# A change to a kernel

A Trainium2 kernel in raw Bass. Each change is traced through the code before it is run; then its result is given, and at the end why.

## The inputs

From the reference program:

~~~python
D_MODEL = 1024
BATCH = 1
SEQ = 256
DEPTH = 2
HEAD_DIM = 64
HGRN_WIDTH = D_MODEL // 4
HGRN_HEADS = HGRN_WIDTH // HEAD_DIM
HGRN_KEY_DIM = HEAD_DIM
HGRN_VAL_DIM = HEAD_DIM
HGRN_KEY_WIDTH = HGRN_HEADS * HGRN_KEY_DIM
HGRN_CHUNK = 64
ATTN_WIDTH = 3 * D_MODEL // 8
ATTN_HEADS = ATTN_WIDTH // HEAD_DIM
DILATED_PAIRS = ((128, 1), (512, 4), (2048, 16))
ATTN_BLOCK = 128
NUM_BUCKETS = 32
MAX_DISTANCE = 2048
SSM_WIDTH = D_MODEL - HGRN_WIDTH - ATTN_WIDTH
SSM_HEADS = SSM_WIDTH // HEAD_DIM
SSM_GROUPS = 2
SSM_STATE = 128
SSM_CONV = 4
SSM_CHUNK = 64
SSM_CONV_CH = SSM_WIDTH + 2 * SSM_GROUPS * SSM_STATE
MIX_WIDTH = HGRN_WIDTH + ATTN_WIDTH + SSM_WIDTH
IN_SIZES = (HGRN_KEY_WIDTH, HGRN_KEY_WIDTH, HGRN_WIDTH, HGRN_WIDTH, ATTN_WIDTH, ATTN_WIDTH, ATTN_WIDTH, SSM_WIDTH, SSM_CONV_CH, SSM_HEADS)
IN_COLS = 2 * HGRN_KEY_WIDTH + 2 * HGRN_WIDTH + 3 * ATTN_WIDTH + SSM_WIDTH + SSM_CONV_CH + SSM_HEADS
PEER_HEADS = 8
PEER_NKEYS = 128
PEER_DKEY = 128
def setup_inputs(seed=0):
    out = dict(first_inputs(seed))
    for name, value in second_inputs(seed + 1).items():
        if name != "x":
            out[name + "_2"] = value
    return out
def setup_inputs(seed=0):
    import zlib
    import numpy as np
    out = dict(_drawn_inputs(seed))
    spreads = {}
    factors = {'hgrn_norm_w': 6.446,
     'q_norm_w': 8.0,
     'k_norm_w': 8.0,
     'rel_bias': 3.554,
     'ssm_d': 5.503,
     'ssm_norm_w': 3.073,
     'ffn_norm_w': 8.0,
     'peer_w_query': 2.682,
     'peer_sub_keys': 2.692,
     'peer_down': 2.978,
     'peer_up': 2.681,
     'norm_mix_2': 4.598,
     'norm_ffn_2': 2.954,
     'norm_final_2': 8.21,
     'rg_conv_b_2': 3.059,
     'rg_b_a_2': 29.031,
     'rg_b_x_2': 22.028,
     'nsa_b_gate_2': 64.0,
     'nsa_pe_k_2': 64.0,
     'nsa_pe_v_2': 64.0}
    for name, (base, spread) in spreads.items():
        noise = np.random.default_rng([zlib.crc32(name.encode()), seed]).standard_normal(out[name].shape)
        drawn = base * np.exp(spread * noise) if base else spread * noise
        out[name] = jnp.asarray(drawn.astype(out[name].dtype))
    for name, factor in factors.items():
        out[name] = (out[name] * factor).astype(out[name].dtype)
    return out
~~~

## The kernel

This version passes the check below. Parts that the changes do not touch are left out, as marked.

~~~python
from contextlib import ExitStack
import numpy as np
import concourse.bass as bass
from concourse import mybir
F32 = mybir.dt.float32
U32 = mybir.dt.uint32
U8 = mybir.dt.uint8
ALU = mybir.AluOpType
ACT = mybir.ActivationFunctionType
AX = mybir.AxisListType
P = 128
T = 256
TT = T // P
D = 1024
# ... lines 15 to 27 left out
NKEYS = 128
# ... lines 29 to 42 left out
GT0, GT1, GT2 = 192, 160, 152
HALF = NKEYS // 2
GROUP = 4
GROUPS = DT_TOK // GROUP
TILES0, TILES1, TILES2 = 64, 32, 8
TILES = TILES0 + TILES1 + TILES2
GBUF = 4
CUT = tuple(HALF + 3 + 31 * n // 20 for n in range(GROUPS))
LATE_TILES = range(HALF, NKEYS, 2)
# ... lines 52 to 58 left out
LATE_ROWS_AT = 48
LATE_ROWS_PAIR = 70
PAIRS = NKEYS
# ... lines 62 to 69 left out
def group_of(j):
    return 0 if j < TILES0 else 1 if j < TILES0 + TILES1 else 2
# ... lines 72 to 93 left out
def program(nc, I, out):
    ctx = ExitStack()
    with ctx:
# ... lines 97 to 116 left out
        fold = sb("fold_parts", [P, 64 + 32 + 32])
# ... lines 118 to 122 left out
        bank = [ctx.enter_context(nc.psum_tensor(f"bank{i}", [P, 512], F32)) for i in range(8)]
# ... lines 124 to 181 left out
        at4 = Places(HALF * DT_TOK)
# ... lines 183 to 191 left out
        ACC, GX = at4(3, D), at4(2, D)
# ... lines 193 to 196 left out
        at4 = Places(NKEYS * DT_TOK + 2 * 2 * D)
        QT = at4(PH, T)
        at5 = Places(2 * TT * D)
        YG, RG_Y, XR, RG_R, RG_I, RG_T, RG_V, RG_A = (at5(KD, T) for _ in range(8))
        rt = at5(8, 8)
        at6 = Places(2 * TT * D)
        Q8 = at6(KD, T)
        KS = at6(NG, T)
        KW = at6(NG, NC + T + NC)
        VS = at6(2, TT, NG, HD + 1)
        GATE = at6(TT, 48)
        GV = at6(NH, 6)
        SB = at6(3, 798)
        CM = at6(2, 6, HD)
        PTN = at6(2, 1024)
        OA = at6(TT, D)
        HID = at6(2, 2, 30)
        CBIAS = at6(4)
        VC = at6(4, HD + 1)
        assert at5.at <= 24576 and at6.at <= 24576
        at6 = Places(24576)
        ZC = at6(2, 3, T)
        dcon = at6(798)
        valid = at6(TT)
        W2 = at6(2, HD)
        ncol = at6(16)
        nrow = at6(48 + D)
        scratch = ring[:, 2 * SLOT:3 * SLOT]
        IT = scratch[:, 0:3 * DT_TOK].rearrange("p (w t) -> p w t", t=DT_TOK)
        OH1 = scratch[:, 456:1992].rearrange("p (s t n) -> p s t n", s=3, n=P)
        OH2 = scratch[:, 1992:3528].rearrange("p (s t n) -> p s t n", s=3, n=P)
        LATE = scratch[:, 3528:3984].rearrange("p (s t) -> p s t", s=3)
        act_g = scratch[:, 768:1280].rearrange("p (s n) -> p s n", n=T)
        act_c = scratch[:, 1280:2304].rearrange("p (s n) -> p s n", n=T)
        SST = stat[:, 0:24]
        HST = stat[:, 160:184]
        YST = stat[:, 184:196]
        front_names = (
            "norm_squares norm_mean norm_root norm_scaled norm_turned norm_hidden "
            "proj_done proj_out_act proj_out_dve out_added "
            "toeplitz_loaded sel_loaded "
            "gate_exp forget_ready log_forget hgrn_taken ssm_taken mix_part level_exponent level_decay level_qk level_scores level_kept "
            "hgrn_product hgrn_mean hgrn_root hgrn_silu "
            "qk_mean qk_root qk_normed qk_turned qk_T att_scores att_negmax att_probs att_turned "
            "att_PT att_product "
            "conv_done xbc_act dt_bent dt_exp a_exp cum_done small_turned group_scores "
            "xs_turned xs_ready cum_rows decay_exponent decay_ready decayed_scores ssm_product z_silu ssm_mean ssm_root "
            "mix_turned mix_T key_scores scores_copied"
        ).split()
        stream_names = "step_loaded0 step_loaded1 step_loaded2 step_loaded3 step_used hidden_ready stream_added dve_chain".split()
        peer_names = (
            "gate_bent gate_exp_ready choice_ready choice_turned choice_T "
# ... lines 249 to 254 stand in the diff
            "cmp_hidden cmp_bias cmp_biased cmp_act cmp_out cmp_copied nsa_scores nsa_biased nsa_negmax nsa_probs "
            "nsa_turned nsa_PT nsa_product nsa_copied nsa_gates nsa_loaded final_out"
        ).split()
        names = front_names + stream_names + peer_names + mlp_names + late_names
        S = {n: ctx.enter_context(nc.semaphore(n)) for n in names}
        block_loaded = [ctx.enter_context(nc.semaphore(f"block_loaded{i}")) for i in range(SLOTS)]
        cols_loaded = ctx.enter_context(nc.semaphore("cols_loaded"))
        params_loaded = ctx.enter_context(nc.semaphore("params_loaded"))
        zeros_ready = ctx.enter_context(nc.semaphore("zeros_ready"))
        first_loaded = ctx.enter_context(nc.semaphore("first_loaded"))
        const_loaded = ctx.enter_context(nc.semaphore("const_loaded"))
        bias_product = ctx.enter_context(nc.semaphore("bias_product"))
        masks_ready = ctx.enter_context(nc.semaphore("masks_ready"))
        bounds_exp = ctx.enter_context(nc.semaphore("bounds_exp"))
        bounds_done = ctx.enter_context(nc.semaphore("bounds_done"))
        bias_ready = ctx.enter_context(nc.semaphore("bias_ready"))
        bias_stored = ctx.enter_context(nc.semaphore("bias_stored"))
        section_done = ctx.enter_context(nc.semaphore("section_done"))
        section_open = ctx.enter_context(nc.semaphore("section_open"))
        section_passed = ctx.enter_context(nc.semaphore("section_passed"))
        pack_moved = ctx.enter_context(nc.semaphore("pack_moved"))
        pair_loaded = [ctx.enter_context(nc.semaphore(f"pair_loaded{i}")) for i in range(GBUF)]
        out_stored = ctx.enter_context(nc.semaphore("out_stored"))
        toep_dram = nc.dram_tensor("distance_bias_scratch", (AH, 384), F32, kind="Internal").ap()
        block = ctx.enter_context(nc.Block())
        def section_end(eng, n):
            eng.drain().then_inc(section_done, 1)
            eng.wait_ge(section_open, n + 1)
            eng.sem_inc(section_passed, 1)
        @block.sync
        def _(sp):
            def block(n, b, load):
                s = slot_of(n, b)
                sp.dma_start(ring[:, s * SLOT:(s + 1) * SLOT], load(b)).then_inc(block_loaded[s], 16)
            def dense(n, load, loaded=SLOTS):
                for b in range(loaded, SECTION_BLOCKS[n]):
                    if b >= SLOTS:
                        sp.wait_ge(S["proj_done"], 2 * (b - SLOTS + 1) + 2 * (b == HYBRID_BLOCKS - 1))
                    block(n, b, load)
            def clear(group):
                for name in group:
                    sp.sem_clear(S[name])
            def mixer_loads():
                sp.dma_start(TOEP, bass.AP(tensor=toep_dram.tensor, offset=0, ap=[[1, P], [384, AH], [1, T]])).then_inc(
                    S["toeplitz_loaded"], 16)
                sp.dma_start(sel[0:SH, :, :], I["c_sel"]).then_inc(S["sel_loaded"], 16)
            def stream(n, steps, load, ahead=None):
                sp.wait_ge(S["proj_done"], 2 * SECTION_BLOCKS[n])
                for r in range(RING):
                    sp.dma_start(ring[:, r * 2048:(r + 1) * 2048], load(r)).then_inc(S[f"step_loaded{r}"], 16)
                if ahead:
                    sp.wait_ge(S["hidden_ready"], 1)
                    sp.wait_ge(S["hidden_act"], 1)
                    sp.wait_ge(S["hidden_gated"], 1)
                    clear(front_names)
                with sp.Fori(1, steps // RING) as it:
                    for r in range(RING):
                        sp.wait_ge(S["step_used"], it * RING + (r - RING + 1))
                        sp.dma_start(ring[:, r * 2048:(r + 1) * 2048], load(it * RING + r)).then_inc(
                            S[f"step_loaded{r}"], 16)
                if ahead:
                    for b in range(SLOTS):
                        sp.wait_ge(S["step_used"], steps - 2 if b == 0 else steps + 3)
                        block(n + 1, b, ahead)
            def peer(l, load, ahead):
                last_in_slot = {slot_of(l, b): b for b in range(HYBRID_BLOCKS)}
                for i in range(PAIRS):
                    r = buffer_of(l, i)
                    if i < RING:
                        sp.wait_ge(S["proj_done"], 2 * last_in_slot[r // 2] + 2)
                    elif i < PAIRS // 2 + RING:
                        sp.wait_ge(S["hidden_ready"], 2 * (i - RING + 1))
                    else:
                        sp.wait_ge(S["step_used"], i - RING + 1 - PAIRS // 2)
                    sp.dma_start(ring[:, r * 2048:(r + 1) * 2048], load(i)).then_inc(S[f"step_loaded{r}"], 16)
                    if i == PAIRS // 2 + 16:
                        sp.wait_ge(S["hidden_kept"], kept(NKEYS - 1))
                        sp.wait_ge(S["gated"], GROUPS)
# ... lines 333 to 338 stand in the diff
                    if b:
                        sp.wait_ge(S["step_used"], PAIRS // 2 - 4 + 2 * b)
                    block(l + 1, b, ahead)
            def section_clear(n, group):
                sp.wait_ge(section_done, n * 4 + 4)
                sp.sem_inc(section_passed, 1)
                clear(group)
                sp.drain().then_inc(section_open, 1)
            hybrid_block = [lambda b: I["dense_h"][0, b], lambda b: I["dense_h"][1, b]]
            sp.dma_start(X[:], I["x"].rearrange("b (t p) d -> p (b t) d", p=P)).then_inc(first_loaded, 16)
            sp.dma_start(ident[:], I["c_ident"]).then_inc(first_loaded, 16)
            block(0, 0, hybrid_block[0])
            for dst, name in ((lball, "lower_bounds_in"), (arena[:, 30300:31324].rearrange("p (l t) -> p l t", t=P), "c_masks"),
                              (causal, "c_causal"), (anti, "c_anti"), (iota, "c_iota")):
                sp.dma_start(dst[:], I[name]).then_inc(const_loaded, 16)
            sp.dma_start(arena[0:NUM_BUCKETS + 1, 31600:31600 + AH], I["rel_bias_aug"]).then_inc(const_loaded, 16)
            sp.dma_start(arena[0:NUM_BUCKETS + 1, 31700:31700 + 384], I["c_bucket"]).then_inc(const_loaded, 16)
            block(0, 1, hybrid_block[0])
            block(0, 2, hybrid_block[0])
            sp.wait_ge(bias_ready, 1)
            sp.dma_start(toep_dram, arena[0:AH, 32200:32200 + 384]).then_inc(bias_stored, 16)
            sp.wait_ge(bias_stored, 16)
            rg_block = lambda b: I["dense_rg"][b]
            nsa_block = lambda b: I["dense_nsa"][b]
# ... lines 363 to 369 stand in the diff
            section_clear(1, stream_names)
            for dst, name in ((ncol, "cols_nsa"), (nrow, "rows_nsa"), (ZC[:, :, 2, 0:32], "pe_nsa"), (W2[0:64], "w2_nsa"), (dcon, "c_distance"),
                              (valid, "c_valid")):
                src = I[name].partition_broadcast(P) if name == "rows_nsa" else I[name]
                sp.dma_start(dst, src).then_inc(S["nsa_loaded"], 16)
            dense(2, rg_block)
            stream(2, STEPS_MLP, lambda i: I["mlp"][0, i], nsa_block)
            section_clear(2, stream_names + mlp_names)
            dense(3, nsa_block)
            stream(3, STEPS_MLP, lambda i: I["mlp"][1, i])
            y = out["y"].rearrange("b (t p) d -> p (b t) d", p=P)
            for tt in range(TT):
                sp.wait_ge(S["final_out"], tt + 1)
                sp.dma_start(y[:, tt, :], XN[:, tt, :]).then_inc(out_stored, 16)
            sp.wait_ge(out_stored, 16 * TT)
        @block.tensor
        def _(pe):
            mm = nc.tensor.matmul
            section = [0]
            def turn(o, i, n=P):
                return nc.tensor.transpose(o, i, ident[0:n, 0:n])
            def norm(count):
                for _ in range(16):
                    mm(bank[1][:, 0:P], ident[:], ident[:], start=True, stop=True)
                for tt in range(TT):
                    pe.wait_ge(S["norm_scaled"], count * TT + tt + 1)
                    for kq in range(2):
                        for k in range(4):
                            last = turn(bank[tt * 2 + kq][:, k * P:(k + 1) * P],
                                        XN[:, tt, (kq * 4 + k) * P:(kq * 4 + k + 1) * P])
                        last.then_inc(S["norm_turned"], 1)
            def turn_rows(src, turned):
                for tt in range(TT):
                    for kq in range(2):
                        for k in range(4):
                            last = turn(bank[tt * 2 + kq][:, k * P:(k + 1) * P],
                                        src[:, tt, (kq * 4 + k) * P:(kq * 4 + k + 1) * P])
                        last.then_inc(turned, 1)
            def blk(b):
                s = slot_of(section[0], b)
                pe.wait_ge(block_loaded[s], 16 * loads_until(section[0], b))
                if b >= 2:
                    pe.wait_ge(S["proj_out_act"], b - 1)
                    pe.wait_ge(S["proj_out_dve"], b - 1)
                return ring[:, s * SLOT:(s + 1) * SLOT].rearrange("p (k n) -> p k n", k=KD)
            def rows(b, src, n=512, between={}):
                w = blk(b)
                for tt in range(TT):
                    for k in range(KD):
                        last = mm(bank[4 + 2 * (b % 2) + tt][:, 0:n], src[:, k, tt * P:(tt + 1) * P], w[:, k, 0:n],
                                  start=k == 0, stop=k == KD - 1)
                        if k < KD - 1 and (tt, k) in between:
# ... lines 422 to 442 left out
            def columns(b, tiles=4, small=0, between={}):
                w = blk(b)
                for j in range(tiles + bool(small)):
                    m = P if j < tiles else small
# ... lines 447 to 453 left out
            def stream(steps):
                outs = [bank[4 + o] for o in range(4)]
                def up(i, r):
# ... lines 457 to 460 left out
                    last.then_inc(S["hidden_ready"], 1)
# ... lines 462 to 484 left out
            def hybrid(l):
# ... lines 486 to 601 left out
                columns(2, tiles=3, small=SH, between={(1, 3): lambda: level(1), (2, 0): lambda: level(2), (2, 3): lambda: level(3),
# ... lines 603 to 679 left out
                pe.wait_ge(S["hidden_kept"], 2)
                for k in range(KD):
                    for rep in range(2):
                        mm(bank[4 + k // 4][64 * rep:64 * rep + 64, (k % 4) * P:(k % 4 + 1) * P], HT[:, k, GT0:T], ident[:],
                           start=True, stop=True)
                    for rep in range(4):
                        last = mm(bank[6 + k // 4][32 * rep:32 * rep + 32, (k % 4) * P:(k % 4 + 1) * P], HT[:, k, GT1:GT0], ident[:],
                                  start=True, stop=True)
                last.then_inc(S["pair_rows"], 1)
                peer(l)
            def peer(l):
                def hidden(s):
                    i, r = s // 2, buffer_of(l, s // 2)
                    pe.wait_ge(S[f"step_loaded{r}"], 16 * (i // RING + 1))
                    pe.wait_ge(S["hidden_kept"], kept(s - 3) if s >= 3 else 2)
                    w = ring[:, r * 2048 + (s % 2) * 1024:r * 2048 + (s % 2 + 1) * 1024]
                    for k in range(KD):
                        last = mm(bank[s % 3][:, 0:DT_TOK], w[:, k * P:(k + 1) * P], HT[:, k, 0:DT_TOK],
                                  start=k == 0, stop=k == KD - 1)
                    last.then_inc(S["hidden_ready"], 1)
                def gates(n):
                    pe.wait_ge(S["onehots_ready"], GROUP * (n + 1))
                    if n >= 5:
                        pe.wait_ge(S["gated"], n - 4)
                    for j in range(GROUP):
                        last = mm(bank[3 + n % 5][:, j * P:(j + 1) * P], OH1[:, n % 3, j, :], OH2[:, n % 3, j, :],
                                  start=True, stop=True)
                    last.then_inc(S["gates_product"], 1)
                def back(s):
                    i = NKEYS // 2 + s // 2
                    r = buffer_of(l, i)
                    pe.wait_ge(S[f"step_loaded{r}"], 16 * (i // RING + 1))
                    w = ring[:, r * 2048 + (s % 2) * 1024:r * 2048 + (s % 2 + 1) * 1024]
                    for k in range(KD):
                        last = mm(bank[4 + k // 2][:, (k % 2) * DT_TOK:(k % 2 + 1) * DT_TOK], w[:, k * P:(k + 1) * P], HACT[:, s, :],
                                  start=s == 0 and k % 2 == 0, stop=s == NKEYS - 1, skip_group_check=True)
                    if s % 2:
                        last.then_inc(S["step_used"], 1)
                    return last
                for s in range(CHOICE_AT):
                    hidden(s)
                pe.wait_ge(S["choice_ready"], 6)
                for w, src in enumerate((N1, N2, TS)):
                    turn(bank[3 + w][:, 0:P], src[:, 0, :, :].rearrange("p a b -> p (a b)"))
                    turn(bank[3 + w][:, P:DT_TOK], src[0:DT_TOK - P, 1, :, :].rearrange("p a b -> p (a b)"),
                         DT_TOK - P).then_inc(S["choice_turned"], 1)
                for s in range(CHOICE_AT, HALF):
                    hidden(s)
                for s in range(HALF, NKEYS):
                    hidden(s)
                    for n in range(GROUPS):
                        if CUT[n] == s:
                            gates(n)
                pe.wait_ge(S["gated"], GROUPS)
                pe.wait_ge(S["hidden_kept"], kept(CUT[-1] + 2))
                for s in range(NKEYS):
                    if s > CUT[0]:
                        pe.wait_ge(S["late_gated"], s - CUT[0])
                    back(s)
                    if s == LATE_ROWS_AT:
                        for k in range(KD):
# ... lines 741 to 746 stand in the diff
                            last = mm(bank[2 + q][:], pick8[0:TILES2, :], GX[0:TILES2, 0, q * 512:(q + 1) * 512], start=True, stop=True)
                        last.then_inc(S["pair_rows"], 1)
                pe.wait_ge(S["step_used"], PAIRS // 2)
# ... lines 750 to 756 stand in the diff
                for k in range(KD):
                    last = turn(bank[k // 4][:, (k % 4) * P:(k % 4 + 1) * P], OT[:, k, 0:P])
                last.then_inc(S["back_turned"], 1)
                for k in range(KD):
                    last = turn(bank[2 + k // 4][0:DT_TOK - P, (k % 4) * P:(k % 4 + 1) * P], OT[:, k, P:DT_TOK])
                last.then_inc(S["back_turned"], 1)
            for l in range(DEPTH):
                section[0] = l
                hybrid(l)
                section_end(pe, l)
            section[0] = DEPTH
            norm(0)
            pe.wait_ge(S["norm_hidden"], 4)
            for b in range(3):
                columns(b)
            w = blk(3)
            for n in range(4):
                pe.wait_ge(S["conv_done"], n + 1)
                for j in range(2):
                    c = 2 * n + j
                    if c >= 4:
                        pe.wait_ge(S["rg_gate_act"], 2 * (c - 3))
                    for g in range(2):
                        for k in range(2):
                            last = mm(bank[c % 4][:, g * T:(g + 1) * T],
                                      w[:, 2 * n + k, g * 256 + j * P:g * 256 + (j + 1) * P], XR[:, 2 * n + k, :],
                                      start=k == 0, stop=k == 1)
                    last.then_inc(S["rg_gates"], 1)
            pe.wait_ge(S["rg_gates"], KD)
            pe.sem_inc(S["proj_done"], 2)
            columns(4)
            out_halves(5, RG_Y, S["rg_state"])
            norm(1)
            pe.wait_ge(S["norm_hidden"], 8)
            stream(STEPS_MLP)
            section_end(pe, DEPTH)
            section[0] = DEPTH + 1
            norm(0)
            pe.wait_ge(S["norm_hidden"], 4)
            for b in range(3):
                columns(b)
            for b in (3, 4):
                w = blk(b)
                for tt in range(TT):
                    for k in range(KD):
                        mm(bank[b - 3][:, tt * 256:(tt + 1) * 256], HT[:, k, tt * P:(tt + 1) * P], w[:, k, 256:512],
                           start=k == 0, stop=k == KD - 1)
                for g in range(NG):
                    for half in range(2):
                        for k in range(KD):
                            last = mm(bank[4 + 2 * (b % 2) + g // 2][64 * half:64 * half + 64, (g % 2) * T:(g % 2 + 1) * T],
                                      w[:, k, g * HD:(g + 1) * HD], HT[:, k, :], start=k == 0, stop=k == KD - 1)
# ... lines 809 to 890 left out
        def _(pool):
            for l in range(DEPTH):
                pool.wait_ge(S["pack_ready"], 1)
                for h in range(2):
                    pool.dma_start(picked[64 * h:64 * h + 64, :, 0:TILES0],
                                   pack[GT0 - P:P, :, h * TILES0:(h + 1) * TILES0]).then_inc(pack_moved, 16)
                pool.wait_ge(pack_moved, 16 * (22 * l + 2))
                for j in range(TILES):
                    if j == GBUF:
                        for h in range(4):
                            pool.dma_start(picked[32 * h:32 * h + 32, :, TILES0:TILES0 + TILES1],
                                           pack[GT1 - P:GT0 - P, :, h * TILES1:(h + 1) * TILES1]).then_inc(pack_moved, 16)
                    if GBUF < j <= GBUF + 16:
                        h = j - GBUF - 1
                        pool.dma_start(picked[8 * h:8 * h + 8, :, TILES0 + TILES1:TILES],
                                       pack[GT2 - P:GT1 - P, :, h * TILES2:(h + 1) * TILES2]).then_inc(pack_moved, 16)
                    if j == TILES0:
                        pool.wait_ge(pack_moved, 16 * (22 * l + 22))
                    if j >= GBUF:
                        pool.wait_ge(S["pair_added"], j - GBUF + 1)
# ... lines 911 to 916 left out
        def _(act):
# ... lines 918 to 938 left out
            def hybrid(l):
# ... lines 940 to 1006 left out
                      bank[tt * 4 + m % 4][:].rearrange("p (h n) -> p h n", h=4), ACT.Copy).then_inc(S["scores_copied"], 1)
                act.wait_ge(S["scores_copied"], 8)
                act.sem_inc(S["hidden_kept"], 2)
                act.wait_ge(S["pair_rows"], 1)
                for q in range(4):
                    A(GX[:, q // 2, (q % 2) * 512:(q % 2 + 1) * 512], bank[4 + q][:], ACT.Copy).then_inc(S["pair_rows"], 1)
                def hidden(s):
                    g = gated_before(s)
                    act.wait_ge(S["hidden_ready"], s + 1)
                    if g:
                        if s - 3 > CUT[0]:
                            act.wait_ge(S["late_gated"], s - 3 - CUT[0])
                        A(LATE[:, s % 3, 0:g], bank[s % 3][:, 0:g], ACT.Gelu_apprx_tanh).then_inc(S["hidden_kept"], 1)
                    if g < DT_TOK:
                        A(HACT[:, s, g:DT_TOK], bank[s % 3][:, g:DT_TOK], ACT.Gelu_apprx_tanh).then_inc(S["hidden_kept"], 1)
                def gates_ahead(n):
                    act.wait_ge(S["gated"], n + 1)
                    A(HACT[:, CUT[n] + 1:NKEYS, GROUP * n:GROUP * (n + 1)],
                      bank[3 + n % 5][:].rearrange("p (t n) -> p n t", t=GROUP)[:, CUT[n] + 1:NKEYS, :], ACT.Copy).then_inc(
                          S["hidden_kept"], 1)
                def weigh_onehots(n):
                    act.wait_ge(S["onehots_equal"], 2 * (n + 1))
                    for j in range(GROUP):
                        A(OH2[:, n % 3, j, :], OH2[:, n % 3, j, :], ACT.Copy,
                          scale=IT[:, 2, GROUP * n + j:GROUP * n + j + 1]).then_inc(S["onehots_ready"], 1)
                def pair(j):
                    act.wait_ge(S["pair_dot"], j + 1)
                    u = j % 6
                    A(cpair[:, u:u + 1], adot[:, u:u + 1], ACT.Gelu_apprx_tanh).then_inc(S["pair_act"], 1)
                    act.wait_ge(S["pair_act"], j + 1)
                    A(cpair[:, u:u + 1], cpair[:, u:u + 1], ACT.Copy, scale=picked[:, 1, j:j + 1]).then_inc(S["pair_weight"], 1)
                j = 0
                for s in range(HALF):
                    if s in EXP_AT:
                        n = EXP_AT.index(s)
                        act.wait_ge(S["gate_bent"], n + 1)
                        A(CAND[:, ROUTE_ORDER[n], :, 0:16], TS[:, ROUTE_ORDER[n], :, :], ACT.Exp).then_inc(S["gate_exp_ready"], 1)
                    if s in EARLY_PAIR_AT:
                        pair(j)
                        j += 1
                    if s == CHOICE_AT:
                        for w in range(3):
                            act.wait_ge(S["choice_turned"], w + 1)
                            A(IT[:, w, :], bank[3 + w][:, 0:DT_TOK], ACT.Copy).then_inc(S["choice_T"], 1)
                    hidden(s)
                act.wait_ge(S["routing_done"], 1)
                for s in range(HALF, NKEYS):
                    hidden(s)
                    for n in range(GROUPS):
                        if CUT[n] == s - 1:
                            gates_ahead(n)
                    if s < HALF + 3:
                        weigh_onehots(s - HALF)
# ... lines 1060 to 1066 stand in the diff
                    if j == LATE_ROWS_PAIR:
                        act.wait_ge(S["pair_rows"], 6)
                        for q in range(2):
                            A(GX[0:TILES2, 0, q * 512:(q + 1) * 512], bank[2 + q][0:TILES2, :], ACT.Copy).then_inc(S["pair_rows"], 1)
                    if j == LATE_ROWS_PAIR + 14:
                        act.wait_ge(S["pair_rows"], 9)
                        for q in range(2):
                            A(GX[:, 0, q * 512:(q + 1) * 512], bank[2 + q][:], ACT.Copy).then_inc(S["pair_rows"], 1)
                    pair(j)
                    j += 1
                act.wait_ge(S["down_done"], 1)
                for q in range(2):
                    A(OT[:, 2 * q:2 * q + 2, :].rearrange("p a b -> p (a b)"), bank[4 + q][:, 0:2 * DT_TOK], ACT.Copy).then_inc(
                        S["down_copied"], 1)
            def stream_act(steps, func):
                with act.Fori(0, steps // RING) as it:
                    for r in range(RING):
                        act.wait_ge(S["hidden_ready"], it * RING + (r + 1))
                        A(act_g[:, r % 2, :], bank[r % 2][:, 0:T], func).then_inc(S["hidden_act"], 1)
            for l in range(DEPTH):
                hybrid(l)
                section_end(act, l)
            norm(0)
            act.wait_ge(S["dt_bent"], 1)
            A(rt[:, 1, :], rt[:, 0, :], ACT.Exp).then_inc(S["dt_exp"], 1)
            act.sem_inc(S["proj_out_act"], 2)
            def gelu_half(b, tiles):
                for half in range(2):
                    act.wait_ge(S["proj_done"], 2 * b + 1 + half)
                    last = A(YG[:, tiles + 2 * half:tiles + 2 * half + 2, :].rearrange("p a b -> p (a b)"),
                             bank[4 + 2 * (b % 2) + half][:], ACT.Gelu_apprx_tanh)
                last.then_inc(S["proj_out_act"], 1)
            gelu_half(2, 0)
            act.wait_ge(S["rg_half"], 1)
            for c in range(KD):
                act.wait_ge(S["rg_gates"], c + 1)
                for g, dst in enumerate((RG_R, RG_I)):
                    A(dst[:, c, :], bank[c % 4][:, g * T:(g + 1) * T], ACT.Sigmoid,
                      bias=rcol[:, 56 + 8 * g + c:57 + 8 * g + c]).then_inc(S["rg_gate_act"], 1)
                act.wait_ge(S["rg_gate_act"], 2 * c + 2)
                A(RG_T[:, c, :], RG_R[:, c, :], ACT.Tanh, scale=rt[:, 7, c:c + 1]).then_inc(S["rg_tanh"], 1)
            act.sem_inc(S["proj_out_act"], 1)
            for q in range(2):
                act.wait_ge(S["rg_root_in"], q + 1)
                A(RG_V[:, 4 * q:4 * q + 4, :], RG_V[:, 4 * q:4 * q + 4, :], ACT.Sqrt).then_inc(S["rg_root"], 1)
            gelu_half(4, 4)
            norm_added()
            stream_act(STEPS_MLP, ACT.Relu)
            section_end(act, DEPTH)
            norm(0)
            for b in range(2):
                out_half(b, Q8[:, 4 * b:4 * b + 2, :].rearrange("p a b -> p (a b)"), scale=HD ** -0.5)
# ... lines 1119 to 1156 left out
        def _(dve):
# ... lines 1158 to 1212 left out
            def hybrid(l):
# ... lines 1214 to 1217 left out
                if l == 0:
# ... lines 1219 to 1233 left out
                    V.tensor_tensor(fold[:, 0:64], ident[:, 0:64], ident[:, 64:P], ALU.add).then_inc(bounds_done, 1)
                    dve.wait_ge(bounds_done, 7)
                    V.tensor_tensor(fold[:, 64:96], fold[:, 0:32], fold[:, 32:64], ALU.add).then_inc(bounds_done, 1)
                    V.memset(fold[:, 96:128], 0.0).then_inc(bounds_done, 1)
# ... lines 1238 to 1240 left out
                    V.tensor_reduce(fold[:, 120:128], ident[:].rearrange("p (a b) -> p b a", b=8), AX.X, ALU.add).then_inc(bounds_done, 1)
# ... lines 1242 to 1264 left out
                for lv in range(8):
                    if lv < 7:
# ... lines 1267 to 1270 left out
                        split = v[:, :, 0, b - 1:b]
                        if lv < 6:
                            add(V.tensor_tensor(e[:, :, 1, :], v[:, :, 1, :], bc(split, [P, n, b]), ALU.subtract))
                        else:
                            add(V.tensor_copy(e[:, :, 1, :], v[:, :, 1, :]))
                        add(V.tensor_tensor(e[:, :, 0, :], bc(split, [P, n, b]), v[:, :, 0, :], ALU.subtract))
# ... lines 1277 to 1463 left out
                def dot(j):
                    n = len(range(j % GBUF, TILES, GBUF)) * l
                    dve.wait_ge(pair_loaded[j % GBUF], 16 * (n + j // GBUF + 1))
                    if j == TILES0 + TILES1:
                        dve.wait_ge(S["pair_rows"], 11)
# ... lines 1469 to 1471 left out
                def weigh(j):
                    dve.wait_ge(S["pair_weight"], j + 1)
                    rows, c = PAIR[:, j % GBUF, D:2 * D], cpair[:, j % 6:j % 6 + 1]
                    acc = ACC[:, group_of(j), :]
                    if j in (0, TILES0, TILES0 + TILES1):
                        V.tensor_scalar(acc, rows, c, None, ALU.mult).then_inc(S["pair_added"], 1)
                    else:
                        dve.wait_ge(S["pair_added"], j)
                        V.scalar_tensor_tensor(acc, rows, c, acc, ALU.mult, ALU.add).then_inc(S["pair_added"], 1)
                j = 0
                def tiles(count):
                    nonlocal j
                    for _ in range(count):
                        dot(j)
                        if j:
                            weigh(j - 1)
                        j += 1
                def route(a, tile):
# ... lines 1490 to 1537 left out
                    V.tensor_tensor(TS[:, a], TS[:, a], bc(top.unsqueeze(2), [P, PH, 16]), ALU.subtract).then_inc(S["gate_bent"], 1)
# ... lines 1539 to 1553 left out
                    add(V.scalar_tensor_tensor(PBF[:, a], N1[:, a], -4.0, PBF[:, a], ALU.mult, ALU.add))
                    add(V.tensor_tensor(PAF[:, a], PAF[:, a], N1[:, a], ALU.add))
                    sync()
                    iv = I16F[:, a, :, :].rearrange("p (h c) k -> p h c k", c=2)
                    for c, (pf, n) in enumerate(((PAF, N1), (PBF, N2))):
                        link(V.tensor_tensor(EQ[a], bc(iota[:, 0:16].unsqueeze(1).unsqueeze(1), [P, PH, 16, 16]),
                                             bc(pf[:, a].unsqueeze(3), [P, PH, 16, 16]), ALU.is_equal))
                        link(V.tensor_tensor(EQ[a], EQ[a], bc(iv[:, :, c, :].unsqueeze(2), [P, PH, 16, 16]), ALU.mult))
                        done = 3 * ROUTE_ORDER.index(a) + c + 1
                        V.tensor_reduce(n[:, a], EQ[a], AX.X, ALU.add).then_inc(S["choice_ready"], 1)
                        dve.wait_ge(S["choice_ready"], done)
                    dve.wait_ge(S["gate_exp_ready"], ROUTE_ORDER.index(a) + 1)
                    ge = CAND[:, a, :, 0:16]
                    link(V.tensor_reduce(top, ge, AX.X, ALU.add))
                    link(V.reciprocal(share, top))
                    V.tensor_tensor(TS[:, a], ge, bc(share.unsqueeze(2), [P, PH, 16]), ALU.mult).then_inc(S["choice_ready"], 1)
                    dve.wait_ge(S["choice_ready"], 3 * ROUTE_ORDER.index(a) + 3)
                dve.wait_ge(S["scores_copied"], 4)
                route(1, lambda: None)
                link(V.scalar_tensor_tensor(pack[:, 1, :], N1[:, 1, :, :].rearrange("p a b -> p (a b)"), float(NKEYS),
                                            N2[:, 1, :, :].rearrange("p a b -> p (a b)"), ALU.mult, ALU.add))
                link(V.tensor_scalar(pack[:, 0, :].bitcast(U32), pack[:, 1, :], pcol[:, COLS - 1:COLS], None, ALU.add))
                link(V.tensor_copy(pack[:, 1, :], TS[:, 1, :, :].rearrange("p a b -> p (a b)")))
                dve.sem_inc(S["pack_ready"], 1)
                dve.wait_ge(S["scores_copied"], 8)
                dve.wait_ge(S["pair_rows"], 5)
                spots = iter(ROUTE_TILES)
                route(0, lambda: tiles(next(spots)))
                tiles(3)
                dve.wait_ge(S["choice_T"], 3)
                dve.sem_inc(S["routing_done"], 1)
                def onehots(n):
                    if n >= 3:
                        dve.wait_ge(S["gates_product"], n - 2)
                    it = IT[:, :, GROUP * n:GROUP * (n + 1)].unsqueeze(3)
                    V.tensor_tensor(OH1[:, n % 3, :, :], bc(iota[:].unsqueeze(1), [P, GROUP, P]), bc(it[:, 0], [P, GROUP, P]),
                                    ALU.is_equal).then_inc(S["onehots_equal"], 1)
                    V.tensor_tensor(OH2[:, n % 3, :, :], bc(iota[:].unsqueeze(1), [P, GROUP, P]), bc(it[:, 1], [P, GROUP, P]),
                                    ALU.is_equal).then_inc(S["onehots_equal"], 1)
                def keep(n):
                    c = CUT[n] + 1
                    dve.wait_ge(S["gates_product"], n + 1)
                    dve.wait_ge(S["hidden_kept"], kept(CUT[n]))
                    h = HACT[:, 0:c, GROUP * n:GROUP * (n + 1)]
                    V.tensor_tensor(h, h, bank[3 + n % 5][:].rearrange("p (t n) -> p n t", t=GROUP)[:, 0:c, :], ALU.mult).then_inc(
                        S["gated"], 1)
                def late(s):
                    g = gated_before(s)
                    dve.wait_ge(S["hidden_kept"], put_by(s))
                    V.tensor_tensor(HACT[:, s, 0:g], LATE[:, s % 3, 0:g], HACT[:, s, 0:g], ALU.mult).then_inc(S["late_gated"], 1)
                onehots(0)
                tiles(1)
# ... lines 1606 to 1612 stand in the diff
                    for n in range(GROUPS):
                        if CUT[n] == s:
                            keep(n)
                            if n + 3 < GROUPS:
                                onehots(n + 3)
                    if s in LATE_TILES:
                        tiles(1)
                tiles(TILES - j)
                weigh(TILES - 1)
                dve.wait_ge(S["down_done"], 1)
                for q in range(2, 4):
                    V.tensor_copy(OT[:, 2 * q:2 * q + 2, :].rearrange("p a b -> p (a b)"), bank[4 + q][:, 0:2 * DT_TOK]).then_inc(
                        S["down_copied"], 1)
                for tt in range(TT):
                    dve.wait_ge(S["back_turned"], tt + 1)
                    for q in range(2):
                        V.tensor_tensor(X[:, tt, q * 512:(q + 1) * 512], X[:, tt, q * 512:(q + 1) * 512], bank[2 * tt + q][:],
                                        ALU.add).then_inc(S["stream_added"], 1)
            def stream_dve(steps, gated):
                with dve.Fori(0, steps // RING) as it:
                    for r in range(RING):
                        dve.wait_ge(S["hidden_act"], it * RING + (r + 1))
                        g = act_g[:, r % 2, :]
                        V.tensor_tensor(act_c[:, r, :], g, WT[:, bass.ds(it * RING + r, 1), :].rearrange("p a b -> p (a b)") if gated else g,
                                        ALU.mult).then_inc(S["hidden_gated"], 1)
                for o in range(4):
                    dve.wait_ge(S["step_used"], steps + o)
                    tt, c0 = o // 2, (o % 2) * 512
                    V.tensor_tensor(X[:, tt, c0:c0 + 512], X[:, tt, c0:c0 + 512], bank[4 + o][:], ALU.add).then_inc(
                        S["stream_added"], 1)
            for l in range(DEPTH):
                chain.n = 0
                hybrid(l)
                section_end(dve, l)
            chain.n = 0
            lam = rcol[:, 72:80]
            link(V.tensor_scalar(rt[:, 2, :], lam, -1.0, None, ALU.mult))
            V.tensor_tensor(rt[:, 0, :], lam, rt[:, 2, :], ALU.min).then_inc(S["dt_bent"], 1)
            norm(0, rcol[:, 0:8])
            rw = rcol[:, 16:48].rearrange("p (c j) -> p c j", j=4)
            for n in range(4):
                b, half = n // 2, n % 2
                dve.wait_ge(S["proj_done"], n + 1)
                xb = bank[4 + 2 * b + half][:].rearrange("p (c t) -> p c t", c=2)
                for c in range(2):
                    k = 2 * n + c
                    add(V.tensor_scalar(XR[:, k, :], xb[:, c, :], rw[:, k, 3:4], rcol[:, 48 + k:49 + k], ALU.mult, ALU.add))
                sync()
                for j in (1, 2, 3):
                    for c in range(2):
                        k = 2 * n + c
                        add(V.scalar_tensor_tensor(XR[:, k, j:T], xb[:, c, 0:T - j], rw[:, k, 3 - j:4 - j], XR[:, k, j:T],
# ... lines 1665 to 1881 left out
~~~

## The check

Each version is built for the chip and then run in the instruction-level simulator with its race detector on. The run must end, and the outputs must be finite and agree with the reference within bounds. A version can fail by a data race, a semaphore race, a deadlock, NaN or inf, wrong values, a read of memory that it has not written, or a refusal by the build. The simulator fills memory that was never written with NaN and refuses most reads of bytes that still belong to an earlier tile.

## Change 1, to the kernel above

~~~diff
--- before.py
+++ after.py
@@ -249,6 +249,10 @@
             "onehots_equal onehots_ready gates_product hidden_kept gated late_gated routing_done pack_ready "
             "pair_dot pair_act pair_weight pair_added pair_rows down_done down_copied back_turned"
         ).split()
+        routing_names = (
+            "gate_bent gate_exp_ready choice_ready choice_turned choice_T onehots_equal onehots_ready gates_product hidden_kept "
+            "routing_done pack_ready hidden_ready"
+        ).split()
         mlp_names = "hidden_act hidden_gated".split()
         late_names = (
             "rg_gates rg_gate_act rg_half rg_tanh rg_root_in rg_root rg_state "
@@ -333,6 +337,10 @@
                         clear(front_names[:len(front_names) // 2])
                     if i == PAIRS // 2 + 20:
                         clear(front_names[len(front_names) // 2:])
+                    if i == PAIRS // 2 + 48:
+                        sp.wait_ge(S["pair_rows"], 11)
+                        sp.wait_ge(S["pair_added"], LATE_ROWS_PAIR + 16)
+                        clear(routing_names)
                 sp.wait_ge(S["late_gated"], NKEYS - 1 - CUT[0])
                 sp.wait_ge(S["pair_added"], TILES - GBUF)
                 for b in range(SLOTS):
@@ -363,7 +371,7 @@
             mixer_loads()
             dense(0, hybrid_block[0])
             peer(0, lambda i: I["experts"][0, i], hybrid_block[1])
-            section_clear(0, stream_names + peer_names)
+            section_clear(0, [n for n in stream_names + peer_names if n not in routing_names])
             mixer_loads()
             dense(1, hybrid_block[1])
             peer(1, lambda i: I["experts"][1, i], rg_block)
@@ -741,6 +749,11 @@
                             last = mm(bank[2 + k // 4][0:TILES2, (k % 4) * P:(k % 4 + 1) * P], HT[:, k, GT2:GT1], ident[:],
                                       start=True, stop=True)
                         last.then_inc(S["pair_rows"], 1)
+                    if s == LATE_ROWS_AT + 60:
+                        pe.wait_ge(S["pair_rows"], 11)
+                        pe.wait_ge(S["pair_added"], TILES0)
+                        for q in range(2):
+                            mm(bank[2 + q][GT0 - P:P, :], fold[:, 0:64], ACC[:, 0, q * 512:(q + 1) * 512], start=True, stop=True)
                     if s == LATE_ROWS_AT + 24:
                         pe.wait_ge(S["pair_rows"], 8)
                         for q in range(2):
@@ -750,7 +763,6 @@
                 pe.sem_inc(S["down_done"], 1)
                 pe.wait_ge(S["pair_added"], TILES)
                 for q in range(2):
-                    mm(bank[2 + q][GT0 - P:P, :], fold[:, 0:64], ACC[:, 0, q * 512:(q + 1) * 512], start=True, stop=True)
                     mm(bank[2 + q][GT1 - P:GT0 - P, :], fold[:, 64:96], ACC[:, 1, q * 512:(q + 1) * 512], start=True, stop=True)
                     mm(bank[2 + q][0:GT1 - P, :], fold[:, 96:128], ACC[:, 2, q * 512:(q + 1) * 512], start=True, stop=True)
                 pe.wait_ge(S["down_copied"], 4)
@@ -1060,7 +1072,7 @@
                     for n in range(3, GROUPS):
                         if CUT[n - 3] + 2 == s:
                             weigh_onehots(n)
-                    if s < HALF + 2 or s - 2 in LATE_TILES:
+                    if s - 2 in LATE_TILES:
                         pair(j)
                         j += 1
                 while j < TILES:
@@ -1606,7 +1618,6 @@
                 onehots(1)
                 tiles(1)
                 onehots(2)
-                tiles(2)
                 for s in range(HALF, NKEYS):
                     if s > CUT[0]:
                         late(s)
~~~

### Trace

1. The hunks in order.
   - Names: `routing_names`, 12 existing semaphores; nothing allocated.
   - SP `peer`: at `i == PAIRS // 2 + 48` (112), two waits and `clear(routing_names)`.
   - `section_clear(0, ...)`: leaves those 12 out.
   - PE: a block at `s == LATE_ROWS_AT + 60` (108) with waits on `pair_rows` and `pair_added`, then two matmuls into banks 2 and 3, partitions 64:128, from `fold[:, 0:64]` and `ACC[:, 0]`.
   - PE tail: the same two matmuls removed; the `pair_added >= TILES` wait stays.
   - ACT: `s < HALF + 2` removed, so no `pair(j)` at s = 64 and 65.
   - DVE: `tiles(2)` after `onehots(2)` removed.

2. ACT and DVE counts come first. Let R be the sum of `ROUTE_TILES` and E the number of `EARLY_PAIR_AT` trips; both definitions are left out. DVE before the loop traces R + 3 tiles, then `onehots(0)`, one tile, `onehots(1)`, one tile, `onehots(2)`. That was R + 7 tiles and is now R + 5. `tiles` runs `dot(j)` and then `weigh(j - 1)`, so n tiles need n - 1 pairs from ACT.

3. Can DVE starve of pairs? `CUT[0]` = 64 + 3 = 67. ACT at s = 68 runs `gates_ahead(0)`, which waits `gated >= 1`, before any pair of that trip. `gated` comes from `keep(0)`, in DVE trip 67, after the tiles of s = 64 and 66.
   - Before: DVE has R + 9 tiles and needs R + 8 pairs; ACT offers E + 3 (s = 64, 65, 66). Since that version ends, E >= R + 5.
   - After: DVE has R + 7 tiles and needs R + 6 pairs; ACT offers E + 1 (s = 66 only). E >= R + 5 meets it exactly.

4. Can ACT starve of dots? `keep(0)` waits for `kept(67)`, so ACT must finish the pairs of s <= 66 with dots issued before `keep(0)`.
   - Before: E + 3 pairs against R + 9 dots, so E <= R + 6.
   - After: E + 1 against R + 7, again E <= R + 6. Both sides moved by two and the bounds coincide.

5. Does the lost pair at s = 64 and 65 block `weigh_onehots(1)`? It waits `onehots_equal >= 4`, so DVE must have passed `weigh(R + 2)`, which takes R + 3 pairs. `weigh_onehots(2)` takes R + 4. E >= R + 5 gives both before s = 64. The E early pairs need at most R + 6 dots. DVE supplies R + 5 before the loop and one in trip 64, where neither `late` nor `keep` stands in front. Nothing in `onehots(0..2)` waits for ACT beyond `choice_T`. No cycle here.

6. A middle trip and the end. ACT pairs at s = 66, 68, ..., 126 (31 trips), DVE tiles at s = 64, ..., 126 (32 trips). Each `gates_ahead` and `keep` sees both counters lowered by two, so the differences are as before. ACT leaves with E + 31. It was E + 33 and had to be at most 70, or the `j == LATE_ROWS_PAIR` copy would have been skipped and `pair_rows` would never reach 11. It is still at most 70, so the copies at j = 70 and j = 84 are met. `while j < TILES`, `tiles(TILES - j)` and `weigh(TILES - 1)` absorb the remainder; all 104 tiles run.

7. SP at i = 112. Can the new waits deadlock? The load of i = 112 is issued first, so PE can run `back` up to s = 97 (pair 64 + 48). `pair_rows` counts 1 (PE), 5 (ACT, four), 6 (PE at s = 48), 8 (ACT at j = 70), 9 (PE at s = 72), 11 (ACT at j = 84). PE needs only s = 72 for that. `pair_added >= 86` needs `weigh(85)`, hence `dot(86)`, below the `dot(96)` that waits on `pair_rows`. Pool refills after `pair_added`. None of these needs expert 113, so SP proceeds.

8. Is every cleared semaphore finished with?
   - `pair_rows` 11 is reached only inside ACT's final `while`, so ACT has passed its waits on `gate_bent`, `hidden_ready`, `choice_turned`, `onehots_equal` and `routing_done`.
   - `pair_added` 86: DVE leaves its loop with R + 37 tiles. E <= 39 and E >= R + 5 give R <= 34, so at most 71. `weigh(85)` is therefore in the final `tiles`, and every `late` wait on `hidden_kept`, `keep` wait on `gates_product`, and wait on `choice_ready`, `choice_T` and `gate_exp_ready` lies before it.
   - PE: `step_used >= 112 - RING + 1 - 64` is a count from `back`, after all its waits on `hidden_kept`, `onehots_ready` and `choice_ready`.
   - Pool waits `pack_ready` before its first gather, which precedes any `pair_added`.
   - SP's own `hidden_ready` waits end at i < 64 + RING, and its `hidden_kept` wait is at i = 80.

9. Could an increment land after the clear? SP took `hidden_kept >= kept(NKEYS - 1)` at i = 80. The last `CUT` is 67 + 31 * 37 // 20 = 124 if `GROUPS` is 38 (152 / 4), so its `gates_ahead` falls at s = 125, before `hidden(127)`. The body of `kept` is left out. `hidden_ready` 128 was awaited by ACT, `gates_product` up to `GROUPS` by `keep`, and `onehots_ready` by the last `gates`. The rest had their full counts awaited in step 8.

10. Do counts survive into layer 1? The next increments, such as `act.sem_inc(S["hidden_kept"], 2)`, come after `section_end`, which SP opens only after its clear. Leaving the 12 out of `section_clear(0)` therefore still starts layer 1 at zero. `peer(1)` clears again; `section_clear(1, stream_names)` clears `hidden_ready` twice, both before section 2 opens. `gated`, `late_gated` and the `pair_*` names stay in the section-end list.

11. PE at s = 108: is `ACC[:, 0]` final? `pair_added >= TILES0` means `weigh(0..63)` completed, and `group_of` sends those 64 to group 0. Later `weigh` calls write `ACC[:, 1]` and `ACC[:, 2]`, disjoint columns. Layer 1's `weigh(0)` rewrites group 0 only after PE's section drain. `fold[:, 0:64]` was written in layer 0's front part, long before DVE's `pair_added`. Neither wait can hang: s = 108 needs expert 118, after SP's step, and both values are already reached.

12. Banks 2 and 3 at s = 108. `back` uses banks 4 to 7. The last readers of 2 and 3 are ACT's copies at j = 84, whose completion is `pair_rows` 11. Older readers (`hidden`'s bank 2, gates in bank 3) precede those copies or are covered by `gated` and `hidden_kept`. No other engine touches banks 2 and 3 until DVE's add after `back_turned`, so no bank collision follows.

13. Does a later write destroy the result? The tail matmuls go to partitions 32:64 and 0:32, and the transposes to 0:24 (`DT_TOK` = `GT2` = 152, as group 2 starts there). The Trainium skill's PSUM page says `first_mm` clears only bits, per bank and written quadrants. Partitions 64:128 are quadrants 2 and 3, untouched, and the open accumulations sit in other banks. DVE reads after `back_turned` 2, issued by PE later; matmuls complete in program order per the TensorE page. Operand shapes equal the removed ones: K = 128, M = 64, N = 512, fp32, one bank.

14. No fault is found. The riskiest places are the mid-layer clear, closed by `sp.wait_ge(S["pair_added"], LATE_ROWS_PAIR + 16)` with `pair_rows` 11, and the ACT/DVE pairing, closed by the matching shift of two on both sides. The remaining doubt is in left-out lines, `kept` and the route tables among them. The forecast is a pass.

Verdict before the run: it passes the check (chance of passing: 90 in 100).

### Result

The version passed the check. It also gave the right result on a Trainium2 chip.

## Why change 1 passed

A near version deadlocked:

~~~text
DeadlockException: Deadlock detected!
simulate(): machine quiescent with 56 timeline(s) still parked — deadlock:
  core 0 I-10918: parked on SemWait { wait: SyncWait { sync_type: semaphore, id: 181, ant_name: Some("pair_dot"), wait_mode: sem_ge_imm, wait_value: Some(16), wait_reg: None }, receive_overhead_ns: 8 }
  core 0 I-14231: parked on SemWait { wait: SyncWait { sync_type: semaphore, id: 176, ant_name: Some("hidden_kept"), wait_mode: sem_ge_imm, wait_value: Some(70), wait_reg: None }, receive_overhead_ns: 7 }
[cut]
~~~

From that version to this one:

~~~diff
--- before.py
+++ after.py
@@ -1073,5 +1073,5 @@
                         if CUT[n - 3] + 2 == s:
                             weigh_onehots(n)
-                    if s < HALF + 2 or s - 2 in LATE_TILES:
+                    if s - 2 in LATE_TILES:
                         pair(j)
                         j += 1
~~~

The riskiest place is the ACT/DVE meeting at `CUT[0]` = 67. `keep(0)` waits for `kept(CUT[n])`, so ACT must first finish every pair traced up to s = 66, and each `pair(j)` needs `pair_dot >= j + 1`. The rule comes from the code: ACT's pairs before `hidden(67)` must not exceed DVE's dots before `keep(0)`.

With R route tiles and E early pairs, removing `tiles(2)` takes DVE from R + 9 dots to R + 7. The line `if s - 2 in LATE_TILES:` takes ACT from E + 3 pairs to E + 1, so the condition stays E <= R + 6.

The near version kept `if s < HALF + 2 or s - 2 in LATE_TILES:` with DVE already at R + 7. It needed E <= R + 4, but the original kernel, by ending, shows E >= R + 5. Its run parks on `pair_dot` 16, which is `pair(15)`, and on `hidden_kept` 70, likely the wait in `keep(0)`: the initial 2 plus one increment for each of s = 0 to 67. Fifteen dots were done, which fits R + 7 = 15. ACT waits for a dot behind `keep(0)`, while `keep(0)` waits for ACT's `hidden(67)`. In the original, `tiles(2)` supplied the missing dots.

The trace in hindsight. The forecast was right. Steps 3 and 4 decided it: both sides shift by two, so E >= R + 5 and E <= R + 6 hold before and after. E and R rest on the left-out `EARLY_PAIR_AT` and `ROUTE_TILES`, and were bounded from the fact that the original ends; the near run, read as R + 7 = 15 dots, gives R = 8 and so E of 13 or 14. Step 9 rested on the unseen body of `kept` and on `GROUPS` taken as 38. The passing run settles for the simulator that the mid-layer `clear(routing_names)` is ordered and that the early matmuls into banks 2 and 3 survive; the chip run gave the right result too.

To carry over. When a change removes prefetched work from one engine's queue ahead of a cross-engine wait, count how many items the partner engine demands before it can meet that wait, and check that demand and supply fall by the same number.
